# A change to a kernel

A Trainium2 kernel in raw Bass. Each change is traced through the code before it is run; then its result is given, and at the end why.

## The inputs

From the reference program:

~~~python
D_MODEL = 2048
BATCH = 1
SEQ = 256
DEPTH = 2
CHUNK = 64
N_MIXERS = 3
EPS = 1e-6
DA_HEAD_DIM = 128
DA_HEADS = D_MODEL // (2 * DA_HEAD_DIM)
DA_VALUE_DIM = 2 * DA_HEAD_DIM
Q_BLOCK = 128
S5_GROUP = 16
S5_GROUPS = D_MODEL // S5_GROUP
S5_STATE = 64
S5_DT_MIN = 0.001
S5_DT_MAX = 0.1
RET_QK_DIM = 256
RET_HEADS = D_MODEL // RET_QK_DIM
RET_V_DIM = 2 * RET_QK_DIM
ROPE_BASE = 10000.0
D_FF = 4 * D_MODEL
N_A = (DEPTH + N_MIXERS - 1) // N_MIXERS
N_B = (DEPTH + N_MIXERS - 2) // N_MIXERS
N_C = DEPTH // N_MIXERS
F32 = jnp.float32
DEPTH_2 = 1
FOX_HEAD_DIM = 128
FOX_WIDTH = D_MODEL // 2
FOX_HEADS = FOX_WIDTH // FOX_HEAD_DIM
RWKV_HEAD_DIM = 64
RWKV_WIDTH = D_MODEL // 2
RWKV_HEADS = RWKV_WIDTH // RWKV_HEAD_DIM
DECAY_LORA = max(32, int(round(D_MODEL ** 0.5 * 1.8 / 32)) * 32)
AAA_LORA = max(32, int(round(D_MODEL ** 0.5 * 1.8 / 32)) * 32)
RMS_EPS = 1e-6
GN_EPS = 64e-5
L2_EPS = 1e-12
FOX_COLS = sum(FOX_SIZES)
RWKV_COLS = sum(RWKV_SIZES)
def setup_inputs(seed=0):
    out = dict(first_inputs(seed))
    for name, value in second_inputs(seed + 1).items():
        if name != "x":
            out[name + "_2"] = value
    return out
def setup_inputs(seed=0):
    import zlib
    import numpy as np
    out = dict(_drawn_inputs(seed))
    spreads = {}
    factors = {'a_subln': 3.411,
     'b_a_re': 64.0,
     'b_a_im': 30.12,
     'b_log_dt': 36.576,
     'b_b_re': 41.192,
     'b_b_im': 44.288,
     'b_c_re': 42.984,
     'b_c_im': 45.912,
     'fox_forget_bias_2': 21.92,
     'rwkv_w2_2': 4.965,
     'rwkv_a0_2': 5.784,
     'rwkv_r_k_2': 3.746,
     'rwkv_ln_w_2': 4.389,
     'rwkv_ln_b_2': 8.0}
    for name, (base, spread) in spreads.items():
        noise = np.random.default_rng([zlib.crc32(name.encode()), seed]).standard_normal(out[name].shape)
        drawn = base * np.exp(spread * noise) if base else spread * noise
        out[name] = __import__('jax').numpy.asarray(drawn.astype(out[name].dtype))
    for name, factor in factors.items():
        out[name] = (out[name] * factor).astype(out[name].dtype)
    return out
~~~

## The kernel

This version passes the check below. Parts that the changes do not touch are left out, as marked.

~~~python
import math
from contextlib import ExitStack
import concourse.bass as bass
from concourse import mybir
F32 = mybir.dt.float32
F32R = mybir.dt.float32r
ALU = mybir.AluOpType
ACT = mybir.ActivationFunctionType
AX = mybir.AxisListType.X
P = 128
S = 256
MT = S // P
# ... lines 13 to 37 left out
R_HD = 64
R_HEADS = H1 // R_HD
# ... lines 40 to 45 left out
TC = 64
# ... lines 47 to 126 left out
def rwkv_steps():
    pe, act, dve = [], [], [("one",)]
    for m in range(MT):
# ... lines 130 to 135 left out
        dve += [("kkh", m), ("rh", m), ("bh", m), ("kh", m), ("bt", m), ("kt", m)]
# ... lines 137 to 141 left out
    for m in range(MT):
        pe += [("A", m, j) for j in range(4)] + [("L", m), ("AV", m)]
# ... lines 144 to 146 left out
        for lv in range(1, LEVELS + 2):
            for k in range(2):
                pe += [("G", m, lv, k)] if lv <= LEVELS else []
# ... lines 150 to 155 left out
        pe += [("U", m), ("W", m), ("M", m), ("R", m), ("N", m), ("Y", m), ("S", m, 0), ("O", m, 0), ("S", m, 1), ("O", m, 1)]
# ... lines 157 to 193 left out
def build(nc, I, out):
    with ExitStack() as ctx:
        def sb(name, shape, dt=F32):
            return ctx.enter_context(nc.sbuf_tensor(name, shape, dt))
        def sem(name):
            return ctx.enter_context(nc.semaphore(name))
# ... lines 200 to 289 left out
        kr = at("hid", 8, "kr", [P, MT, H1])
        vr = at("hid", 16, "vr", [P, MT, H1])
# ... lines 292 to 303 left out
        bt = [at("mix", 36, "bt0", [P, H1]), at("gain", 4, "bt1", [P, H1])]
        par = at("gain", 0, "par", [P, H1])
        tmp = at("gain", 4, "tmp", [P, H1])
        A4 = [at("xt", 8 + 16 * e, f"A4{e}", [P, 8, 4, TC]) for e in range(2)]
        XG = [at("stg", 4 * k, f"XG{k}", [P, 8, 2, TC]) for k in range(2)]
        QE = at("mix", 40, "QE", [P, R_HEADS, TC])
        QO = [at("hid", 4, "QO0", [P, R_HEADS, TC]), at("hid", 8, "QO1", [P, R_HEADS, TC])]
        AV = at("mix", 44, "AV", [P, R_HEADS, R_HD])
        nU = [at("mix", 32, "nU0", [P, H1]), at("hid", 0, "nU1", [P, H1])]
        WV = [at("mix", 16 * m + 8, f"WV{m}", [P, 2, H1]) for m in range(MT)]
        MM = at("mix", 44, "MM", [P, 2, R_PAIRS, R_HD])
        ST = at("gain", 0, "ST", [P, 2, R_PAIRS, R_HD])
# ... lines 316 to 318 left out
        lnw = at("mix", 8, "lnw", [P, H1])
        lnb = at("mix", 12, "lnb", [P, H1])
# ... lines 321 to 334 left out
        eye64 = sb("eye64", [P, TC])
# ... lines 336 to 350 left out
        RPE, RACT, RDVE = Steps(rpe_names), Steps(ract_names), Steps(rdve_names)
# ... lines 352 to 379 left out
        rs4 = small[:, 132:136]
        ident = sb("ident", [P, P])
        dmask = sb("dmask", [P, P])
        acc = [[ctx.enter_context(nc.psum_tensor(f"acc{a}{m}", [P, NW], F32)) for m in range(MT)] for a in range(2)]
        tp = [ctx.enter_context(nc.psum_tensor(f"tp{b}", [P, 2, S], F32)) for b in range(2)]
        wk = [ctx.enter_context(nc.psum_tensor(f"wk{b}", [P, 2, S], F32)) for b in range(2)]
        raw_in = [sem(f"raw_in{j}") for j in range(RAW)]
        high_done = sem("high_done")
        split_done = sem("split_done")
        unit_used = sem("unit_used")
        acc_free = sem("acc_free")
        gain_first = [sem(f"gain_first{q}") for q in range(QT)]
        gain_spread = sem("gain_spread")
        ones_set = sem("ones_set")
        gain_in = sem("gain_in")
        x_in = [sem(f"x_in{q}") for q in range(QT)]
        ssum_done = sem("ssum_done")
        sumsq_done = sem("sumsq_done")
        std_done = sem("std_done")
        rstd_done = sem("rstd_done")
        scale_done = sem("scale_done")
        scale_own = sem("scale_own")
        x2_done = sem("x2_done")
        xn_done = sem("xn_done")
        group_done = sem("group_done")
        group_high = sem("group_high")
        group_free = sem("group_free")
        relu_done = sem("relu_done")
        const_a = sem("const_a")
        const_b = sem("const_b")
        mask_step = sem("mask_step")
        lam_in = sem("lam_in")
        lam_step = sem("lam_step")
        lam_exp = sem("lam_exp")
        d_pe, d_act, d_dve = sem("d_pe"), sem("d_act"), sem("d_dve")
        out_done = sem("out_done")
        s5_in = sem("s5_in")
        s5_act = sem("s5_act")
        s5_step = sem("s5_step")
        s5_pool = sem("s5_pool")
        s5_turn = sem("s5_turn")
        s5_back = sem("s5_back")
        s5_out = sem("s5_out")
        g_out = [sem(f"g_out{e}") for e in range(S5_L - 1)]
        s5_cin = sem("s5_cin")
        s5_bin = sem("s5_bin")
        powers_out = sem("powers_out")
        kernels_out = sem("kernels_out")
        phases_out = [sem("phases_out0"), sem("phases_out1")]
        powr_out = sem("powr_out")
        powr_in = sem("powr_in")
        rs_made = sem("rs_made")
        rs_summed = sem("rs_summed")
        rs_in = sem("rs_in")
        toep_clear = sem("toep_clear")
        toep_in = sem("toep_in")
        gt_in = [sem(f"gt_in{b}") for b in range(3)]
        rt_in = [sem(f"rt_in{b}") for b in range(4)]
        ft_in = [sem(f"ft_in{b}") for b in range(3)]
        u_in = [sem(f"u_in{q}") for q in range(QT)]
        s_clear = sem("s_clear")
        s_pe, s_act, s_dve, s_pool = sem("s_pe"), sem("s_act"), sem("s_dve"), sem("s_pool")
        glu_added = sem("glu_added")
        prev_in = sem("prev_in")
        shift_out = sem("shift_out")
        shift_mul = sem("shift_mul")
        gate_out = [sem("gate_out0"), sem("gate_out1")]
        f_in = sem("f_in")
        mixmu_in = sem("mixmu_in")
        f_pe, f_act, f_dve = sem("f_pe"), sem("f_act"), sem("f_dve")
# ... lines 450 to 456 stand in the diff
        fin_act = sem("fin_act")
        fin_dve = sem("fin_dve")
        last_done = sem("last_done")
        fin_sum = sem("fin_sum")
        fin_std = sem("fin_std")
        fin_rstd = sem("fin_rstd")
        out_done2 = sem("out_done2")
        block = ctx.enter_context(nc.Block())
        @block.sync
        def _(sp):
            t = Tally()
            def load(c, j, src):
                sp.wait_ge(split_done, c * UNITS + (j + 1))
                sp.dma_start(raw[:, j % RAW], src).then_inc(raw_in[j % RAW], 16)
            def stream(w, n):
                c0 = t.chunk
                wv = w.rearrange("(u k p) n -> u p k n", k=UK, p=P)
                with sp.Fori(0, n) as i:
                    for j in range(UNITS):
                        load(i + c0, j, wv[j][:, :, bass.ds(i * NW, NW)])
                t.chunk += n
            def stream_mlp(w1, w2):
                c0 = t.chunk
                w1v = w1.rearrange("(u k p) n -> u p k n", k=UK, p=P)
                w2v = w2.rearrange("(b r) n -> b r n", r=D)
                with sp.Fori(0, FB) as b:
                    for c in range(4):
                        for j in range(UNITS):
                            load(b * 8 + (c0 + c), j, w1v[j][:, :, bass.ds(b * D + c * NW, NW)])
                    for c in range(4):
                        for j in range(UNITS):
                            rows = w2[bass.ds(b * D + j * UK * P, UK * P), c * NW:(c + 1) * NW]
                            load(b * 8 + (c0 + 4 + c), j, rows.rearrange("(k p) n -> p k n", p=P))
                t.chunk += 8 * FB
            def load_g(b):
                n = b % 3
                src = g_dram.rearrange("(h q e g) s c r p -> h (g s c) q e (r p)", h=2, e=2, g=2)
                for h in range(2):
                    sp.dma_start(gt[:, n, 2 * h:2 * h + 2].rearrange("p e r s -> p e (r s)"), src[h, :, b]).then_inc(gt_in[n], 16)
            def load_r(b):
                n = b % 4
                src = r_dram.rearrange("p (h q e) c s -> p h q (e c s)", h=2, e=2)[:, :, b]
                sp.dma_start(rt[:, n].rearrange("p (h e) c s -> p h (e c s)", h=2), src).then_inc(rt_in[n], 16)
            def load_f(b):
                n = b % 3
                src = f_dram.rearrange("h p (q e) r s -> p h q (e r s)", e=2)[:, :, b]
                sp.dma_start(ft[:, n].rearrange("p (h e) r s -> p h (e r s)", h=2), src).then_inc(ft_in[n], 16)
            def s5_stream(c_last):
                sp.wait_ge(unit_used, c_last * UNITS + UNITS + SPLIT)
                sp.wait_ge(s5_out, 32)
                for e in range(S5_L - 1):
                    sp.wait_ge(g_out[e], 16)
                sp.wait_ge(powers_out, 32)
                for b in range(2):
                    sp.wait_ge(phases_out[b], 16 * 4)
                for b in range(3):
                    load_g(b)
                    load_r(b)
                    load_f(b)
                load_r(3)
                for k in range(1, S5_B):
                    if 3 <= k + 2 < S5_B:
                        sp.wait_ge(s_pe, SPE["g", k - 1])
                        load_g(k + 2)
                    if 4 <= k + 1 < S5_B:
                        sp.wait_ge(s_pool, SPOOL["zs", k - 3])
                        load_r(k + 1)
                    if 3 <= k:
                        sp.wait_ge(s_pe, SPE["y", k - 3])
                        load_f(k)
# ... lines 527 to 582 left out
        def _(pool):
# ... lines 584 to 594 left out
            def second_layer_masks():
# ... lines 596 to 613 left out
                keep(eye64[:], [[-1, TC]], 0, 1, 1.0, ALU.not_equal)
                keep(eye64[:], [[-1, TC]], -TC, 1, 1.0, ALU.not_equal)
# ... lines 616 to 640 left out
                for t in (level, mask2):
                    mlink(nc.gpsimd.tensor_copy(t[TC:P, :, 0:TC], t[TC:P, :, TC:P]))
                mlink(nc.gpsimd.tensor_copy(mask2[:, :, TC:P], mask2[:, :, 0:TC]))
# ... lines 644 to 742 left out
                pool.wait_ge(powr_in, 16)
                sh = [P, 8, 8, 8]
                four = lambda t: t.rearrange("p a (h l) -> p a h l", h=8)
                ta, tb = four(tmul[:, 0]), four(tmul[:, 1])
                for i in range(S5_PAIRS // 8):
                    b = i % 2
                    pairs = slice(8 * i, 8 * i + 8)
                    hi = [powr[:, 1, c, pairs].unsqueeze(3).broadcast_to(sh) for c in range(2)]
                    lo = [powr[:, 0, c, pairs].unsqueeze(2).broadcast_to(sh) for c in range(2)]
                    if i >= 2:
                        pool.wait_ge(phases_out[b], 16 * (i // 2))
                    for c in range(2):
                        link(nc.gpsimd.tensor_tensor(ta, hi[0], lo[c], ALU.mult))
                        link(nc.gpsimd.tensor_tensor(tb, hi[1], lo[1 - c], ALU.mult))
                        link(nc.gpsimd.tensor_tensor(four(tmade[:, b, :, c]), ta, tb, ALU.add if c else ALU.subtract))
                    pool.dma_start(r_dram[:, pairs], tmade[:, b]).then_inc(phases_out[b], 16)
                    g, e = i // S5_L, i % S5_L
                    rows = slice(64 * g + 16 * e, 64 * g + 16 * e + 16)
                    src = k_dram.rearrange("h q (a g c) n -> g c (h q a) n", a=4, g=2)[g][:, :, 0:(S5_L - e) * S5_C]
                    pool.dma_start(Tt[rows, :, e * S5_C:], src).then_inc(toep_in, 16)
                    if i == 5:
                        pool.dma_start(gain[:], norms[2].broadcast_to([P, D])).then_inc(gain_in, 16)
                for b in range(2):
                    pool.wait_ge(phases_out[b], 16 * 4)
                for q in range(QT):
                    h, cols = q // 2, slice((q % 2) * NW, (q % 2 + 1) * NW)
                    for m in range(MT):
                        pool.wait_ge(xn_done, MT * (QT * 2 + q) + m + 1)
                        rows = slice(64 * h + 32 * m, 64 * h + 32 * m + 32)
                        for e in range(S5_L):
                            pool.dma_start(U2[rows, e, cols], xn[e:P:S5_L, m, q * NW:(q + 1) * NW]).then_inc(u_in[q], 16)
            def s5_states():
                for b in range(S5_B):
                    w, n = rc[b % 3], b % 2
                    blocks = w[:].rearrange("p a r x n -> p (a r) x n")
                    table = lambda c: rt[:, b % 4, :, c].unsqueeze(1).broadcast_to([P, 2, 4, S5_N])
                    pool.wait_ge(s_dve, SDVE["z", b, 1])
                    SPOOL.mark(s_pool, nc.gpsimd.tensor_tensor(zz[:, 0], blocks[:, 2:4], table(0), ALU.mult), "zc", b)
                    pool.wait_ge(s_act, SACT["n", b])
                    SPOOL.mark(s_pool, nc.gpsimd.tensor_tensor(zz[:, 1], blocks[:, 1:3], table(1), ALU.mult), "zs", b)
                    if b >= 2:
                        pool.wait_ge(s_pe, SPE["y", b - 2])
                    pool.wait_ge(s_pool, SPOOL["zs", b])
                    SPOOL.mark(s_pool, nc.gpsimd.tensor_tensor(xs[:, n, :, :, 1:], zz[:, 0, :, :, 0:S5_N - 1], zz[:, 1, :, :, 0:S5_N - 1],
                                                               ALU.add), "x", b)
                    pool.wait_ge(s_pool, SPOOL["x", b])
            def previous_tokens():
                for n in range(8):
                    par = 1 - n % 2
                    pool.wait_ge(acc_free, 2 * (SECOND_FILL + 8 + n) + 6)
                    pool.wait_ge(shift_out, 2 * n + 1)
                    pool.dma_start(prev[1:P], stg[0:P - 1, par]).then_inc(prev_in, 16)
                    pool.dma_start(prev[0:1, 1], stg[P - 1:P, par, 0]).then_inc(prev_in, 16)
                    if n:
                        pool.dma_start(mixmu[:], I["rwkv_shift_mix_2"][:, n * NW:(n + 1) * NW].broadcast_to([P, NW])).then_inc(mixmu_in, 16)
            def delta_parameters():
                def bcast(name, dst, s):
                    pool.dma_start(dst, I[name].broadcast_to([P, H1])).then_inc(s, 16)
                pool.wait_ge(f_dve, FDVE["og", 1])
                for m in range(MT):
                    for v, (low, bias) in enumerate((("rwkv_w2_2", "rwkv_w0_2"), ("rwkv_a2_2", "rwkv_a0_2"))):
                        pool.dma_start(lw2[m][0:LORA, v], I[low][0]).then_inc(r_low_in[m], 16)
                        pool.dma_start(lw2[m][LORA:LORA + 1, v], I[bias]).then_inc(r_low_in[m], 16)
                    if m == 0:
                        pool.wait_ge(shift_out, 17)
                        bcast("rwkv_k_k_2", par[:], r_par_in)
                for m in range(MT):
                    if m:
                        pool.wait_ge(r_dve, RDVE["kt", m - 1])
                        bcast("rwkv_k_k_2", par[:], r_par_in)
                    pool.wait_ge(r_dve, RDVE["kk0", m])
# ... lines 814 to 832 stand in the diff
                if n == 5:
                    pool.wait_ge(mix_done, 2)
                if n == 2:
                    s5_tables()
                if n and n != 2:
                    pool.dma_start(gain[:], g.broadcast_to([P, D])).then_inc(gain_in, 16)
                if n == 4:
                    pool.dma_start(gain2[:], I["norm_gain_2"][0:1].broadcast_to([P, D])).then_inc(gain_in, 16)
                if n == 4:
                    previous_tokens()
                    delta_parameters()
                if n == 0:
                    second_layer_masks()
                if n == 2:
                    s5_states()
        @block.tensor
        def _(pe):
            t = Tally()
            def product(c, fill, par, aH, aL, mid=None, first=None, n=NW, between=None, slots=SLOTS):
                pe.wait_ge(acc_free, fill * 2 + 2)
                for j in range(UNITS):
                    if j == HALF and mid is not None:
                        mid()
                    if first is not None:
                        first(j)
                    if between is not None and j in slots:
                        between(slots.index(j))
                    pe.wait_ge(high_done, c * UNITS + (j + 1))
                    for u in range(UK):
                        k = j * UK + u
                        for m in range(MT):
                            rows, bank = slice(m * P, m * P + P), acc[par][m][:, 0:n]
                            nc.tensor.matmul(bank, aH[:, k, rows], wH[:, j % SPLIT, u, 0:n], start=k == 0, stop=False)
                            nc.tensor.matmul(bank, aL[:, k, rows], wH[:, j % SPLIT, u, 0:n], start=False, stop=False)
                    pe.wait_ge(split_done, c * UNITS + (j + 1 + RAW))
                    for u in range(UK):
                        k = j * UK + u
                        for m in range(MT):
                            rows, bank = slice(m * P, m * P + P), acc[par][m][:, 0:n]
                            last = nc.tensor.matmul(bank, aH[:, k, rows], wL[:, j % SPLIT, u, 0:n],
                                                    start=False, stop=k == KT - 1)
                    last.then_inc(unit_used, 1)
            def turn(n, blocks):
                pe.wait_ge(group_free, n + 1)
                for src, dst in blocks:
                    last = nc.tensor.transpose(dst, src, ident[:])
                last.then_inc(group_done, 1)
            def turn_wide(src, ready=None):
                for g in range(GROUPS):
                    if ready:
                        ready(g)
                    n = t.group + g
                    turn(n, [(src[:, m, (2 * g + k) * P:(2 * g + k + 1) * P], tp[g % 2][:, k, m * P:m * P + P])
                             for k in range(2) for m in range(MT)])
                t.group += GROUPS
            def ready(n0):
                return lambda j: pe.wait_ge(group_free, n0 + j + 3)
            def turn_stg(n, par):
                for g in range(2):
                    turn(n + g, [(stg[:, par, m, (2 * g + k) * P:(2 * g + k + 1) * P],
                                  tp[g][:, k, m * P:m * P + P]) for k in range(2) for m in range(MT)])
            def norm_turn():
                n0 = t.group
                turn_wide(xn, lambda g: pe.wait_ge(xn_done, MT * (QT * t.norm + g // 2 + 1)))
                t.norm += 1
                return ready(n0)
            def lead_turn(q):
                pe.wait_ge(xn_done, MT * (QT * (t.norm - 1) + q + 1))
                for g in (2 * q, 2 * q + 1):
                    turn(t.lead + g, [(xn[:, m, (2 * g + k) * P:(2 * g + k + 1) * P], tp[g % 2][:, k, m * P:m * P + P])
                                      for k in range(2) for m in range(MT)])
# ... lines 904 to 1260 left out
            C = [tp[0], tp[1], wk[0], wk[1]]
            C = [b[:].rearrange("p a s -> p (a s)") for b in C]
            B = [acc[0][0], acc[0][1], acc[1][0], acc[1][1]]
            B = [b[:] for b in B] + C
# ... lines 1265 to 1269 left out
            def prep_lin(m):
# ... lines 1271 to 1280 left out
                RPE.mark(r_pe, last, "lin", m)
            def prep_cum(m):
# ... lines 1283 to 1290 left out
                RPE.mark(r_pe, last, "cum", m)
            def prep_tot(m):
# ... lines 1293 to 1295 left out
                RPE.mark(r_pe, last, "tot", m)
            def prep_turn(m, part):
                wait(("T", m, 3) if part else ("E3", m))
                pairs = ((kkh[m][:], "kkh"), (rr[:, m], "rh")) if part else ((E1[m][:], "bh"), (E2[m][:], "kh"))
                for i, (src, name) in enumerate(pairs):
                    wait(name_dve=(name, m))
                    for q in range(2):
# ... lines 1303 to 1307 left out
                        RPE.mark(r_pe, last, "T", m, 4 * part + 2 * i + q)
# ... lines 1309 to 1333 left out
            half = [slice(0, TC), slice(TC, P)]
            quads = [(a, b) for a in range(2) for b in range(2)]
            heads = sorted(range(R_HEADS), key=lambda h: (h % 8, h))
            nat = lambda h: 2 * (h % 8) + h // 8
            head = lambda h: slice(nat(h) * R_HD, (nat(h) + 1) * R_HD)
            place = lambda p, c, lv: half[1 - c] if p % 2 and lv in (2, 4) else half[c]
            for m in range(MT):
                for j in range(4):
                    if m:
                        if j == 2:
                            wait(("Y", m - 1, 1))
                        wait(name_dve=("O", m - 1, 1) if j == 3 else ("S", m - 1, 1))
                    elif j == 2:
                        turn_half(fo, range(2, 4))
                    elif j == 3:
                        pe.wait_ge(group_free, t.group + 6)
                    b0 = (0, 2, 6, 4)[j]
                    for pp in range(2):
                        for v in range(2):
                            for e, c in quads:
                                p = 2 * j + pp
                                o = B[b0 + e].rearrange("q (a t) -> q a t", t=TC)[half[c ^ v], 4 * pp + v:4 * pp + c + 3:2 + c - v]
                                last = nc.tensor.matmul(o, bkT[m][half[e], p, v, half[c]], kkrT[m][half[e], p, :, half[c]],
                                                        start=True, stop=True)
                    RPE.mark(r_pe, last, "A", m, j)
                wait(name_dve=("A", m, 1, 1))
                for p in range(R_PAIRS):
                    for e, c in quads:
                        last = nc.tensor.matmul(B[2 * e][half[c], p * TC:(p + 1) * TC], kkrT[m][half[e], p, 0, half[c]],
                                                bkT[m][half[e], p, 0, half[c]], start=True, stop=True)
                RPE.mark(r_pe, last, "L", m)
                wait(name_dve=("A", m, 3, 1))
                wait(("vx", m, 1))
                for h in range(R_HEADS):
                    for c in range(2):
                        last = nc.tensor.matmul(B[6 + h // 8][half[c], (h % 8) * TC:(h % 8 + 1) * TC], A4[h // 8][half[1 - c], h % 8, 1],
                                                WV[m][half[1 - c], c, head(h)], start=True, stop=True)
                RPE.mark(r_pe, last, "AV", m)
                for lv in range(LEVELS + 1):
                    q = QO[m] if lv % 2 else QE
                    for k in range(2):
                        if lv:
                            wait(("H", m, lv, k, 1), ("Q", m, lv, k, 1))
                        else:
                            wait(("AV", m, 1) if k else None, ("xi", m, k))
                        if lv < LEVELS:
                            for p in range(8):
                                cols = slice((p // 2) * TC, (p // 2 + 1) * TC)
                                for c in range(2):
                                    r = place(p, c, lv)
                                    g = XG[k][r, p, 1] if lv else A4[k][r, p, 0]
                                    last = nc.tensor.matmul(B[2 * k + p % 2][place(p, c, lv + 1), cols], g, q[r, 8 * k + p],
                                                            start=True, stop=True)
                            RPE.mark(r_pe, last, "G", m, lv + 1, k)
                        for p in range(8):
                            for c in range(2):
                                r = place(p, c, lv)
                                if 0 < lv < LEVELS - 1:
                                    x, cols = XG[k][r, p], slice((p // 2) * P, (p // 2 + 1) * P)
                                else:
                                    x, cols = XG[k][r, p, 0] if lv else A4[k][r, p, 0], slice((p // 2) * TC, (p // 2 + 1) * TC)
                                last = nc.tensor.matmul(B[4 + 2 * k + p % 2][place(p, c, lv + 1), cols], q[r, 8 * k + p], x,
                                                        start=True, stop=True)
                        RPE.mark(r_pe, last, "H", m, lv + 1, k)
                wait(("H", m, LEVELS + 1, 1, 1))
                for name, b0 in (("U", 0), ("W", 2)):
                    for h in heads:
                        for c in range(2):
                            src = kkh[m][half[c], head(h)] if name == "U" else AV[half[c], h]
                            last = nc.tensor.matmul(B[b0 + nat(h) // 8][half[c], (nat(h) % 8) * TC:(nat(h) % 8 + 1) * TC],
                                                    XG[h // 8][half[c], h % 8, 0], src, start=True, stop=True)
                    RPE.mark(r_pe, last, name, m)
                wait(("U", m, 1))
                for p in range(R_PAIRS):
                    for c, e in quads:
                        cols = slice(p * P + 64 * e, p * P + 64 * e + 64)
                        last = nc.tensor.matmul(B[c][half[e], p * TC:(p + 1) * TC], nU[m][half[c], cols], bt[m][half[c], cols],
                                                start=True, stop=True)
                RPE.mark(r_pe, last, "M", m)
                for p in range(R_PAIRS):
                    for c, e in quads:
                        cols = slice(p * P + 64 * e, p * P + 64 * e + 64)
                        last = nc.tensor.matmul(B[4 + c][half[e], p * TC:(p + 1) * TC], nU[m][half[c], cols], A4[e][half[c], p, 2 + c],
# ... lines 1417 to 1428 stand in the diff
                    for c in range(2):
                        last = nc.tensor.matmul(B[6 + nat(h) // 8][half[c], cols], A4[h // 8][:, h % 8, 2 + c], WV[m][:, c, head(h)],
                                                start=True, stop=True)
                RPE.mark(r_pe, last, "Y", m)
                for c in range(2):
                    if c == 0:
                        wait(("M", m, 1))
                        if m:
                            wait(name_dve=("S", m - 1, 1))
                    else:
                        wait(name_dve=("S", m, 0))
                    for p in range(R_PAIRS):
                        for e in range(2):
                            last = nc.tensor.matmul(B[c][half[e], p * TC:(p + 1) * TC], MM[half[e], c, p], ST[half[e], c, p],
                                                    start=True, stop=True)
                    RPE.mark(r_pe, last, "S", m, c)
                    wait(name_dve=("R", m, 1))
                    for p in range(R_PAIRS):
                        for e in range(2):
                            last = nc.tensor.matmul(B[4 + e][half[c], p * TC:(p + 1) * TC], kkrT[m][half[e], p, 1, half[c]], ST[half[e], c, p],
                                                    start=True, stop=True)
                    RPE.mark(r_pe, last, "O", m, c)
            t.group += 4
            pe.wait_ge(r_dve, RDVE["S", 1, 1])
            pe.wait_ge(group_free, t.group + 2)
            c0, f0, g0 = t.chunk, t.fill, t.group + 4
            def mixed_turn(c):
                pe.wait_ge(mix_done, 2 * c + 2)
                turn_stg(g0 + 2 * c, c % 2)
            for c in range(4):
                for j in range(UNITS):
                    par = j // HALF
                    if j % HALF == 0:
                        pe.wait_ge(acc_free, (f0 + 2 * c + par) * 2 + 2)
                        if par and c:
                            mixed_turn(c - 1)
                        elif par:
                            pe.wait_ge(r_dve, RDVE["ob", 1])
                            turn_half(zb, range(2))
                    if c == 0 and par:
                        if j == HALF + 1:
                            turn_half(zb, range(2, 4))
                        pe.wait_ge(group_free, t.group + j - HALF + 3)
                    pe.wait_ge(high_done, (c0 + c) * UNITS + (j + 1))
                    for u in range(UK):
                        k = j * UK + u
                        for m in range(MT):
                            rows, bank = slice(m * P, m * P + P), acc[par][m][:]
                            nc.tensor.matmul(bank, xH[:, k, rows], wH[:, j % SPLIT, u], start=k % 8 == 0, stop=False)
                            nc.tensor.matmul(bank, xL[:, k, rows], wH[:, j % SPLIT, u], start=False, stop=False)
                    pe.wait_ge(split_done, (c0 + c) * UNITS + (j + 1 + RAW))
                    for u in range(UK):
                        k = j * UK + u
                        for m in range(MT):
                            rows, bank = slice(m * P, m * P + P), acc[par][m][:]
                            last = nc.tensor.matmul(bank, xH[:, k, rows], wL[:, j % SPLIT, u], start=False, stop=k % 8 == 7)
                    last.then_inc(unit_used, 1)
            t.chunk += 4
            t.fill += 8
            t.group += 12
            def last_turn(j):
                if j == 6:
                    mixed_turn(3)
                pe.wait_ge(group_free, g0 + j + 3)
            product(t.chunk, t.fill, 0, hH, hL, first=last_turn)
            for c in range(1, 3):
                product(t.chunk + c, t.fill + c, c % 2, hH, hL)
            def last_high(j, m):
                for u in range(UK):
                    k, rows = j * UK + u, slice(m * P, m * P + P)
                    nc.tensor.matmul(acc[1][m][:], hH[:, k, rows], wH[:, j % SPLIT, u], start=k == 0, stop=False)
# ... lines 1500 to 1523 left out
        def _(act):
            t = Tally()
            def split(c, half, small=False, units=None):
                for j in units or range(half * HALF, half * HALF + HALF):
# ... lines 1528 to 1975 left out
            C = [tp[0], tp[1], wk[0], wk[1]]
            C = [b[:].rearrange("p a s -> p (a s)") for b in C]
            B = [acc[0][0], acc[0][1], acc[1][0], acc[1][1]]
            B = [b[:] for b in B] + C
# ... lines 1980 to 1983 left out
            def prep_slot(p):
# ... lines 1985 to 1993 left out
                if s == 1:
                    act.wait_ge(r_dve, RDVE["kks", m])
                    RACT.mark(r_act, nc.scalar.activation(rsm[:, 1], rsm[:, 0], ACT.Sqrt), "sqrt", m)
                    act.wait_ge(r_pe, RPE["lin", m])
# ... lines 1998 to 2005 left out
                if s == 3:
# ... lines 2007 to 2010 left out
                    factor("E0", bt[m], 0, m)
                    factor("E3", par, 2, m)
                if s == 6:
                    act.wait_ge(r_pe, RPE["tot", m])
                    RACT.mark(r_act, nc.scalar.activation(lamT[:, m].rearrange("p a c -> p (a c)"), C[3][:, 0:2 * R_PAIRS], ACT.Exp), "lam", m)
                if s in (7, 9):
                    if s == 7:
                        act.wait_ge(r_dve, RDVE["bt", m])
                    for i in range(2 * s - 14, 2 * s - 10):
                        dst = (bkT if i < 4 else kkrT)[m][:, 4 * (i % 2):4 * (i % 2) + 4, (i // 2) % 2]
                        act.wait_ge(r_pe, RPE["T", m, i])
# ... lines 2022 to 2029 left out
            def end(m):
                act.wait_ge(r_dve, RDVE["vs", m])
                RACT.mark(r_act, nc.scalar.activation(rsm[:, 5], rsm[:, 4], ACT.Sqrt, bias=gn_eps, scale=1.0 / R_HD), "sd", m)
            for m in range(MT):
                act.wait_ge(r_pe, RPE["L", m])
                for c in range(2):
                    RACT.mark(r_act, nc.scalar.copy(WV[m][(1 - c) * TC:(2 - c) * TC, c], vr[c * TC:(c + 1) * TC, m]), "vx", m, c)
                act.wait_ge(r_pe, RPE["AV", m])
                for e in range(2):
                    RACT.mark(r_act, nc.scalar.copy(AV[:, 8 * e:8 * e + 8].rearrange("p a s -> p (a s)"), B[6 + e]), "AV", m, e)
                for lv in range(1, LEVELS + 2):
                    for k in range(2):
                        act.wait_ge(r_pe, RPE["H", m, lv, k])
                        for i in range(2):
                            x, b = XG[k].rearrange("p (a i) v t -> p a i v t", i=2)[:, :, i], B[4 + 2 * k + i]
                            if 1 < lv < LEVELS:
                                h = nc.scalar.copy(x.rearrange("p a v t -> p a (v t)"), b.rearrange("p (a w) -> p a w", a=4))
                            else:
                                h = nc.scalar.copy(x[:, :, 1 if lv == 1 else 0], b[:, 0:4 * TC].rearrange("p (a t) -> p a t", a=4))
# ... lines 2049 to 2051 left out
                act.wait_ge(r_pe, RPE["U", m])
                for q in range(2):
                    RACT.mark(r_act, nc.scalar.mul(nU[m][:, q * NW:(q + 1) * NW], B[q], -1.0), "U", m, q)
                act.wait_ge(r_pe, RPE["W", m])
                for q in range(2):
                    for c in range(2):
                        rows = slice(c * TC, (c + 1) * TC)
                        RACT.mark(r_act, nc.scalar.mul(WV[m][rows, c, q * NW:(q + 1) * NW], B[2 + q][rows], -1.0), "W", m, 2 * q + c)
                act.wait_ge(r_pe, RPE["M", m])
                for c in range(2):
                    RACT.mark(r_act, nc.scalar.copy(MM[:, c].rearrange("p a s -> p (a s)"), B[c]), "M", m, c)
                act.wait_ge(r_pe, RPE["Y", m])
                for q in range(2):
                    RACT.mark(r_act, nc.scalar.copy(yy[m][:, q * NW:(q + 1) * NW], B[6 + q]), "Y", m, q)
# ... lines 2066 to 2114 left out
        def _(dve):
            t = Tally()
            def split(c, half, small=False, units=None):
                for j in units or range(half * HALF, half * HALF + HALF):
# ... lines 2119 to 2446 left out
            def phases():
                dve.wait_ge(s5_turn, 1)
                for g in range(2):
                    half = slice(64 * g, 64 * g + 64)
                    src = wk[0][half].rearrange("p a s -> p (a s)")[:, 0:3 * P].rearrange("p (v s g) -> p v s g", v=3, g=2)
                    nc.vector.tensor_copy(srs[half], src[:, :, :, g]).then_inc(s5_back, 1)
            def turned_matrices(b, dst, sign):
                for g in range(2):
                    half = slice(64 * g, 64 * g + 64)
                    src = wk[b % 2][half].rearrange("p a s -> p (a s)").rearrange("p (s g c) -> p s g c", g=2, c=S5_C)
                    nc.vector.tensor_scalar(dst(half, (b % 4) * 16, b // 4, g), src[:, :, g], sign if b >= 4 else 1.0,
                                            None, ALU.mult).then_inc(s5_back, 1)
            def output_matrices(b):
                dve.wait_ge(s5_turn, b + 2)
                turned_matrices(b, lambda half, s0, r, g: cT[half, s0:s0 + 16, r], -1.0)
            def input_matrices_turned(b):
                dve.wait_ge(s5_pool, S5_HIGH if b < 4 else S5_CLEAR)
                dve.wait_ge(s5_turn, b + 10)
                turned_matrices(half_order[b], lambda half, s0, r, g: bpad[half, s0:s0 + 16, r, g], 1.0)
# ... lines 2466 to 2661 left out
            def shift_mix(n):
                c = 9 + n
                dst = (rr, kr, vr, zb)[n // 2]
# ... lines 2665 to 2720 left out
            C = [tp[0], tp[1], wk[0], wk[1]]
            C = [b[:].rearrange("p a s -> p (a s)") for b in C]
            B = [acc[0][0], acc[0][1], acc[1][0], acc[1][1]]
            B = [b[:] for b in B] + C
            hd = lambda t: t.rearrange("p (h n) -> p h n", n=R_HD)
            wide = lambda t: t.unsqueeze(2).broadcast_to([P, R_HEADS, R_HD])
            over = lambda t: t.unsqueeze(1).broadcast_to([P, 8, TC])
# ... lines 2728 to 2733 left out
            def normed_keys(m):
                if m:
                    dve.wait_ge(r_pe, RPE["T", m - 1, 7])
                kk = kkh[m]
                dve.wait_ge(r_par_in, 16 * (3 * m + 1))
                step(TT(kk[:], kr[:, m], par[:], ALU.mult), "kk0", m)
# ... lines 2740 to 2753 left out
            def keys_mixed(m):
# ... lines 2755 to 2758 left out
                step(nc.vector.scalar_tensor_tensor(kr[:, m], tmp[:], 1.0, kr[:, m], ALU.add, ALU.mult), "k'", m)
                own("kk", m)
                step(TT(sa[m][:], kkh[m][:], sa[m][:], ALU.mult), "b", m)
            def running(m):
                dve.wait_ge(r_pe, RPE["cum", m])
# ... lines 2764 to 2766 left out
            def bonus(m):
                own("k'", m)
                step(TT(tmp[:], rr[:, m], kr[:, m], ALU.mult), "bo0", m)
# ... lines 2770 to 2774 left out
            def decayed(m):
                dve.wait_ge(r_act, RACT["E3", m])
                step(TT(kkh[m][:], kkh[m][:], bt[m][:], ALU.mult), "kkh", m)
# ... lines 2778 to 2780 left out
            def prep_slot(p):
# ... lines 2782 to 2802 left out
                if s == 5:
                    own("bh", m)
                    step(TT(E2[m][:], kr[:, m], E2[m][:], ALU.mult), "kh", m)
                if s == 6:
                    own("kkh", m)
                    step(TT(bt[m][:], sa[m][:], par[:], ALU.mult), "bt", m)
                    step(TT(kr[:, m], kr[:, m], par[:], ALU.mult), "kt", m)
# ... lines 2810 to 2815 left out
            def end_mean(m):
# ... lines 2817 to 2820 left out
                step(nc.vector.tensor_scalar(rsm[:, 3], rsm[:, 3], -1.0 / R_HD, None, ALU.mult), "nm", m)
# ... lines 2822 to 2832 left out
            def end_gated(m):
                y = yy[m]
                own("vs", m)
                step(TT(hd(y2[:]), hd(vr[:, m]), wide(rsm[:, 8 + m]), ALU.mult), "bv", m)
# ... lines 2837 to 2840 left out
                dve.wait_ge(r_ln_in, 32)
                own("yn", m)
                step(TT(y[:], y[:], lnw[:], ALU.mult), "yw", m)
                own("yw", m)
                step(TT(y[:], y[:], lnb[:], ALU.add), "yb", m)
# ... lines 2846 to 2849 left out
            def gate_ahead():
                step(TT(hd(y2[:]), hd(vr[:, 1]), wide(rsm[:, 9]), ALU.mult), "bv", 1)
                own("bv", 1)
                step(TT(y2[:], y2[:], lnb[:], ALU.add), "tb", 1)
                own("tb", 1)
                step(TT(y2[:], y2[:], zb[:, 1], ALU.mult), "tz", 1)
                step(TT(zb[:, 1], zb[:, 1], lnw[:], ALU.mult), "lz", 1)
# ... lines 2857 to 2867 left out
            for m in range(MT):
                for j in range(4):
# ... lines 2870 to 2873 left out
                    dve.wait_ge(r_pe, RPE["A", m, j])
                    b0 = (0, 2, 6, 4)[j]
                    for e in range(2):
                        dst = A4[e][:, 2 * j:2 * j + 2].rearrange("p a x t -> p a (x t)")
                        by = mask2[:].rearrange("p w t -> p (w t)").unsqueeze(1).broadcast_to([P, 2, 4 * TC])
                        step(TT(dst, B[b0 + e].rearrange("p (a x) -> p a x", a=2), by, ALU.mult), "A", m, j, e)
                dve.wait_ge(r_pe, RPE["L", m])
# ... lines 2881 to 2883 left out
                for k in range(2):
                    h8 = slice(8 * k, 8 * k + 8)
                    own("A", m, 3, k)
                    step(TT(A4[k][:, :, 0], A4[k][:, :, 0], over(eye64[:]), ALU.add), "gi", m, k)
                    step(TT(QE[:, h8], eight(B[2 * k]), over(level[:, 0, 0:TC]), ALU.mult), "x0", m, k)
                    own("x0", m, k)
                    step(TT(QE[:, h8], QE[:, h8], over(eye64[:]), ALU.add), "xi", m, k)
                for k in range(2):
                    own("gi", m, k)
                    step(TT(XG[k][:, :, 0], A4[k][:, :, 0], over(level[:, 1, 0:TC]), ALU.mult), "xt", m, k)
                for lv in range(1, LEVELS + 1):
                    for k in range(2):
                        q = (QO[m] if lv % 2 else QE)[:, 8 * k:8 * k + 8].rearrange("p (a i) t -> p a i t", i=2)
                        by = level[:, lv + 1, 0:TC].unsqueeze(1).broadcast_to([P, 4, TC])
                        dve.wait_ge(r_pe, RPE["G", m, lv, k])
                        for i in range(2):
                            g = B[2 * k + i][:, 0:4 * TC].rearrange("p (a t) -> p a t", a=4)
# ... lines 2901 to 2905 left out
                dve.wait_ge(r_pe, RPE["R", m])
                for c in range(2):
                    dst = kkrT[m][:, :, 1, c * TC:(c + 1) * TC]
                    step(TT(dst, dst, eight(B[4 + c]), ALU.add), "R", m, c)
                if m:
                    gate_ahead()
                for c in range(2):
# ... lines 2913 to 2915 left out
                    if c or m:
                        dve.wait_ge(r_pe, RPE["O", m, 0] if c else RPE["O", m - 1, 1])
                    else:
                        dve.wait_ge(shift_mul, 17)
                    step(TT(new, ST[:, c], lamT[:, m, :, c:c + 1].broadcast_to([P, R_PAIRS, R_HD]), ALU.mult), "sl", m, c)
                    dve.wait_ge(r_pe, RPE["N", m])
                    own("sl", m, c)
                    step(TT(new, new, eight(B[2 + c]), ALU.add), "sn", m, c)
                    dve.wait_ge(r_pe, RPE["S", m, c])
                    own("sn", m, c)
                    step(TT(new, new, eight(B[c]), ALU.add), "S", m, c)
                dve.wait_ge(r_pe, RPE["O", m, 1])
                dve.wait_ge(r_act, RACT["Y", m, 1])
                for e in range(2):
                    dst = yy[m][:].rearrange("p (a e s) -> p a e s", e=2, s=R_HD)[:, :, e]
                    step(TT(dst, dst, eight(B[4 + e]), ALU.add), "O", m, e)
# ... lines 2932 to 2994 left out
_INS = ['x', 'norm_mix', 'norm_mlp', 'norm_final', 'a_w_in', 'a_lambda', 'a_subln', 'a_w_out',
# ... lines 2996 to 2998 left out
        'rwkv_r_k_2', 'rwkv_ln_w_2', 'rwkv_ln_b_2', 'w_proj_fox_2', 'w_proj_rwkv_2', 'w_out_2',
# ... lines 3000 to 3015 left out
~~~

## The check

Each version is built for the chip and then run in the instruction-level simulator with its race detector on. The run must end, and the outputs must be finite and agree with the reference within bounds. A version can fail by a data race, a semaphore race, a deadlock, NaN or inf, wrong values, a read of memory that it has not written, or a refusal by the build. The simulator fills memory that was never written with NaN and refuses most reads of bytes that still belong to an earlier tile.

## Change 1, to the kernel above

~~~diff
--- before.py
+++ after.py
@@ -450,7 +450,6 @@
         r_low_in = [sem("r_low_in0"), sem("r_low_in1")]
         r_par_in = sem("r_par_in")
         r_ln_in = sem("r_ln_in")
-        r_stacked = sem("r_stacked")
         r_pe, r_act, r_dve = sem("r_pe"), sem("r_act"), sem("r_dve")
         gates_in = [sem("gates_in0"), sem("gates_in1")]
         mix_done = sem("mix_done")
@@ -814,19 +813,9 @@
                     bcast("rwkv_k_a_2", par[:], r_par_in)
                     pool.wait_ge(r_dve, RDVE["ka", m])
                     pool.dma_start(par[:], I["rwkv_r_k_2"].rearrange("o h n -> o (h n)").broadcast_to([P, H1])).then_inc(r_par_in, 16)
-                for m in range(MT):
-                    pool.wait_ge(r_pe, RPE["G", m, 2, 0])
-                    for e in range(2):
-                        for c in range(2):
-                            own, other = slice(c * TC, (c + 1) * TC), slice((1 - c) * TC, (2 - c) * TC)
-                            of_b = bt[m][own].rearrange("p (a e s) -> p a e s", e=2, s=R_HD)[:, :, e]
-                            of_k = kr[own, m].rearrange("p (a e s) -> p a e s", e=2, s=R_HD)[:, :, e]
-                            nc.gpsimd.tensor_copy(A4[e][own, :, c], of_b).then_inc(r_stacked, 1)
-                            nc.gpsimd.tensor_copy(A4[e][other, :, c], of_k).then_inc(r_stacked, 1)
-                    if m == 0:
-                        pool.wait_ge(r_pe, RPE["Y", 0])
-                        bcast("rwkv_ln_w_2", lnw[:], r_ln_in)
-                        bcast("rwkv_ln_b_2", lnb[:], r_ln_in)
+                pool.wait_ge(r_pe, RPE["L", 0])
+                bcast("rwkv_ln_w_2", lnw[:], r_ln_in)
+                bcast("rwkv_ln_b_2", lnb[:], r_ln_in)
             for n, g in enumerate(norms):
                 if n:
                     pool.wait_ge(xn_done, MT * QT * n)
@@ -1417,12 +1406,15 @@
                                                 start=True, stop=True)
                 RPE.mark(r_pe, last, "R", m)
                 wait(("W", m, 3))
-                pe.wait_ge(r_stacked, 8 * (m + 1))
                 for p in range(R_PAIRS):
                     for c, e in quads:
                         cols = slice(p * P + 64 * e, p * P + 64 * e + 64)
-                        last = nc.tensor.matmul(B[2 + c][half[e], p * TC:(p + 1) * TC], A4[e][:, p, c], WV[m][:, c, cols],
-                                                start=True, stop=True)
+                        nc.tensor.matmul(B[2 + c][half[e], p * TC:(p + 1) * TC], kr[half[c], m, cols], vr[half[c], m, cols],
+                                         start=True, stop=False)
+                    for c, e in quads:
+                        cols = slice(p * P + 64 * e, p * P + 64 * e + 64)
+                        last = nc.tensor.matmul(B[2 + c][half[e], p * TC:(p + 1) * TC], bt[m][half[c], cols], WV[m][half[c], c, cols],
+                                                start=False, stop=True)
                 RPE.mark(r_pe, last, "N", m)
                 for h in heads:
                     cols = slice((nat(h) % 8) * TC, (nat(h) % 8 + 1) * TC)
~~~

### Trace

1. The hunks in order.
   - Hunk 1 removes the semaphore `r_stacked`.
   - Hunk 2, on the Pool queue, removes the copies of `bt` and `kr` into `A4`, with the wait on `RPE["G", m, 2, 0]`. It also moves the loads of `lnw` and `lnb` from behind `RPE["Y", 0]` to behind `RPE["L", 0]`.
   - Hunk 3, on the PE queue, removes `pe.wait_ge(r_stacked, 8 * (m + 1))`. Step "N" becomes two matmuls per output block: one on `kr` and `vr` with start, one on `bt` and `WV` that accumulates. Both write `B[2 + c]`, that is `acc[1][0]` and `acc[1][1]`.

2. Semaphore count. Was `r_stacked` used anywhere else that is printed? The old increments were 2 x 2 x 2 = 8 per m, and the only printed wait was the removed one for 8 and 16. Increments and wait go together, so no printed wait is left without a producer. `r_ln_in` still receives two DMAs of 16, and the printed `dve.wait_ge(r_ln_in, 32)` still matches.

3. Arithmetic of the new N. The old stationary operand `A4[e][:, p, c]` held `bt` on its own half and `kr` of that half on the other half. The old moving operand `WV[m][:, c, cols]` holds -W on rows `c * TC` ("W" step). On the other rows it holds `vr[c * TC:(c + 1) * TC, m]` (the "vx" copy to rows `(1 - c) * TC`). The contraction over 128 rows was therefore bt.T @ (-W) + kr.T @ v, each over chunk c. The new pair computes kr.T @ vr over `half[c]` plus bt.T @ `WV[m][half[c], c]`. For p=0, c=1, e=0: `cols` is 0:64, rows are 64:128, and the output is `B[3][0:64, 0:64]`. For p=7, c=0, e=1: `cols` is 960:1024 and the output is `B[2][64:128, 448:512]`. The sums agree.

4. Does a later start wipe a partial sum? The Trainium skill (PSUM page) states that a starting matmul clears the written-bits over the whole 2 KiB bank for the quadrants it writes. For one p the four starts go to four different pairs: bank `B[2]` or `B[3]`, upper or lower half. The four accumulating matmuls follow before p+1 starts. At p=1 the starts clear bits of p=0 columns, but that group is finished and the data stay. Row tiles: c fixes both the rows and the bank, so one bank never sees two row tiles in this step. This closes.

5. Operand availability. `bt[m]` was already read in step "M" a few lines earlier under the same name. `kr[:, m]` receives "kt" right after "bt" on the DVE, before the DVE's "A" steps for that m. PE waits `name_dve=("A", m, 3, 1)` before "AV", so "kt" precedes N. `vr` is only read by the printed steps from here on (`vx`, `bv`).

   Could `QO[1]` at `hid` 8 overwrite `kr[:, 0]`, which sits at `hid` 8 to 12, before N of m=0? The printed DVE loop for m=1 waits `RPE["G", 1, lv, k]`, and those matmuls are issued after N of m=0. The Trainium skill (TensorE page) states that matmuls complete in program order, so the read is over by then. The `Q` write line itself is left out. The surrounding wait is enough for what is printed.

6. The moved load: which bytes does it write? `lnw = at("mix", 8, "lnw", [P, H1])` and `lnb = at("mix", 12, "lnb", [P, H1])`. H1 is 1024 columns of four bytes, so 4096 bytes each. The offsets are in KiB: `kr` at `hid` 8 and `vr` at `hid` 16 are each 2 x 1024 x 4 = 8192 bytes, eight units apart. So `lnw` covers `mix` 8 to 12 and `lnb` covers `mix` 12 to 16.

   Who else holds these bytes? `WV = [at("mix", 16 * m + 8, ..., [P, 2, H1]) ...]` puts `WV[0]` at `mix` 8 with 8192 bytes, hence 8 to 16. The two loads cover `WV[0]` exactly: `lnw` lies on `WV[0][:, 0]` and `lnb` on `WV[0][:, 1]`.

7. When is `WV[0]` live? ACT writes it at "vx", which begins with `act.wait_ge(r_pe, RPE["L", 0])`. PE reads it in "AV" of m=0 after `wait(("vx", m, 1))`. ACT writes W rows into it after "W". PE reads it in N of m=0, by the new `WV[m][half[c], c, cols]`, and again in "Y" of m=0 by `WV[m][:, c, head(h)]`. The last reader is Y of m=0, which is the event the old wait named.

8. Does anything on the Pool queue hold the loads back until then? Before them stand the waits in the second parameter loop, the last printed being `RDVE["ka", m]` with m=1, followed by the load of `rwkv_r_k_2`. These belong to the preparation, not to the main loop over m. After them comes only `pool.wait_ge(r_pe, RPE["L", 0])`. The removed wait on `RPE["G", 0, 2, 0]` is gone as well, and even that preceded N.

   The moment L of m=0 completes, two queues are released by the same increment: ACT for the "vx" copies into `mix` 8 to 16, and Pool for DMA writes into `mix` 8 to 16. No wait runs between them in either direction. PE's AV reads wait on "vx", not on `r_ln_in`. The only printed consumer of `r_ln_in` is the DVE much later.

9. Consequence. A DMA write overlaps an ACT write with nothing ordering them, and it overlaps PE reads in AV, N and Y of m=0. If the DMA lands after "vx", AV multiplies the layer-norm weights in place of v. If the later ACT "W" writes land on top, `lnw` is damaged for the final scaling. Values would be wrong too, but the unordered accesses exist on every schedule. The second load, `lnb`, has the same fault on `WV[0][:, 1]`.

10. Weighing. The N rewrite holds in arithmetic, in written-bits and in operand order. The moved load does not: it is released by the event that opens the life of `WV[0]` instead of the one that closes it. The race detector should report the DMA against the ACT copy, or against PE's reads, before any output is compared. No build rule or cyclic wait appears earlier. The forecast is a data race.

Verdict before the run: it fails with a data race (chance of passing: 3 in 100).

### Result

The version failed with a data race.

~~~text
RaceCondition: Single-core race (core 0)
WRITE(WV0_156) without proper synchronization with prior op WRITE(lnw_164) that updates r_ln_in to 16, but this WRITE only waited on r_ln_in >= 0. The prior op is SDMA packets on SWDGE queue 0 (qPoolDynamic) engines 0,1,2,3,4,5,6,7,8,9,10,11,12,13,14,15 (#115 on engine 0).
Prior Instruction I-3127 :  PL DMACopy wait:S[r_pe]>=27 out=[dt.float32@lnw_164_set:[[1024, 128], [1, 1024]]] in=[dt.float32@in_rwkv_ln_w_2_dram_set:[[0, 128], [1, 1024]]] queue=qPoolDynamic mode=Copy oob_is_err=True cce_op=AluOpType.bypass single_packet=False ant_dge_precooked=False  update:S[r_ln_in]+=16
Current Instruction I-24412 : ACT TensorCopy wait:S[r_pe]>=27 out=[dt.float32@WV0_156_set+131072:[[2048, 64], [1, 1024]]] in=[dt.float32@vr_119_set:[[2048, 64], [1, 1024]]]  update:S[r_act]++1
~~~

## Trying a fix

Steps 6 to 9 found this: the I-3127 load of `lnw_164` and the I-24412 "vx" copy into `WV0_156` at partition 64 both wait only for `r_pe` 27, here `RPE["L", 0]`. A repair must release both loads after the last reader, Y of m=0.

~~~diff
--- before.py
+++ after.py
@@ -814,5 +814,5 @@
                     pool.wait_ge(r_dve, RDVE["ka", m])
                     pool.dma_start(par[:], I["rwkv_r_k_2"].rearrange("o h n -> o (h n)").broadcast_to([P, H1])).then_inc(r_par_in, 16)
-                pool.wait_ge(r_pe, RPE["L", 0])
+                pool.wait_ge(r_pe, RPE["Y", 0])
                 bcast("rwkv_ln_w_2", lnw[:], r_ln_in)
                 bcast("rwkv_ln_b_2", lnb[:], r_ln_in)
~~~

Y of m=0 follows AV and N on PE, and N waited for `("W", m, 3)`, so every ACT write and PE read of `WV[0]` precedes both loads. No PE step up to Y needs `r_ln_in`, so no cycle arises, and its count stays 32. The remaining risk is the new N: its longer reads of `kr`, `vr` and `bt` could meet a left-out writer that the first race hid. The printed orders close, so passing is likely. Chance of passing: 88 in 100.

The patched version passed the check.

The run confirms the wait on `RPE["Y", 0]` in the simulator; the patched version was not run on a chip. It cures the fault: the one line orders both loads behind the last printed use of `WV[0]`. It gives up the earlier release of those loads, and with it their overlap with the steps from L to Y of m=0. The new N and the removal of `r_stacked` stay.

## Why change 1 failed

The rule, from the message and the layout code: two accesses to the same bytes, at least one of them a write, need an order. Before the change `pool.wait_ge(r_pe, RPE["Y", 0])` gave it.

A chip could be harmed. A load landing after "vx" and before AV's reads gives AV norm weights in place of values; one landing before is overwritten by the "vx" and "W" copies. Not run on a chip.

The trace in hindsight. The forecast before the first run was right, by the true cause. Steps 6 to 8 decided it, and they hold.

Step 9's case of AV needs the load to land before AV's reads as well as after "vx". Step 5 rested partly on a left-out line, the `Q` write, and said so.

The rewritten N, closed in steps 3 to 5, also stands in the patched version, so that run settles in the simulator the doubts on its sums, written-bits and `kr`. The `lnb` load of step 9 has the same fault; the message does not name it, and the patched version orders it by the same wait on Y.

To carry over. When a wait before a prefetch is moved earlier, look up the destination's byte range in the overlay, list every other name on those bytes, and check that each of their accesses is ordered either before the load or after the last use of what it brings in.
